# A change to a kernel

A Trainium2 kernel in Tile. Each change is traced through the code before it is run; then its result is given, and at the end why.

## The inputs

From the reference program:

~~~python
D_MODEL = 1024
BATCH = 1
SEQ = 256
DEPTH = 2
D_MIX = D_MODEL
S5_WIDTH = D_MIX // 4
S5_GROUP = 16
S5_NGROUPS = S5_WIDTH // S5_GROUP
S5_STATE = 64
SSD_WIDTH = (3 * D_MIX) // 8
SSD_HEADDIM = 64
SSD_HEADS = SSD_WIDTH // SSD_HEADDIM
SSD_NGROUPS = 2
SSD_STATE = 128
SSD_CHUNK = 128
GDN_WIDTH = D_MIX - S5_WIDTH - SSD_WIDTH
GDN_HEADDIM = 64
GDN_HEADS = GDN_WIDTH // GDN_HEADDIM
GDN_CHUNK = 64
CONV_K = 4
D_FF = 3584
N_EXPERTS = 8
TOP_K = 2
N_DENSE = (DEPTH + 1) // 2
N_MOE = DEPTH // 2
EPS = 1e-6
SSD_CONV_DIM = SSD_WIDTH + 2 * SSD_NGROUPS * SSD_STATE
GDN_CONV_DIM = 3 * GDN_WIDTH
IN_SIZES = (S5_WIDTH, SSD_WIDTH, SSD_CONV_DIM, SSD_HEADS, GDN_CONV_DIM, GDN_WIDTH, GDN_HEADS, GDN_HEADS)
D_IN_PROJ = sum(IN_SIZES)
IN_SPLITS = tuple(sum(IN_SIZES[:i + 1]) for i in range(len(IN_SIZES) - 1))
kernel_name = "hymba_s5_ssd_gdn_moe_trunk"
_first_inputs = setup_inputs
_narrow_inputs = setup_inputs
~~~

The reference program's inputs, by name, type and shape:

~~~text
x: float32 [1, 256, 1024]
norm_mix: float32 [2, 1024]
w_in: float32 [2, 1024, 3090]
w_out: float32 [2, 1024, 1024]
s5_a_re: float32 [2, 16, 64]
s5_a_im: float32 [2, 16, 64]
s5_b_re: float32 [2, 16, 64, 16]
s5_b_im: float32 [2, 16, 64, 16]
s5_c_re: float32 [2, 16, 16, 64]
s5_c_im: float32 [2, 16, 16, 64]
s5_d: float32 [2, 16, 16]
s5_log_step: float32 [2, 16]
s5_w_glu: float32 [2, 256, 256]
s5_norm: float32 [2, 256]
ssd_conv_w: float32 [2, 4, 896]
ssd_conv_b: float32 [2, 896]
ssd_dt_bias: float32 [2, 6]
ssd_a_log: float32 [2, 6]
ssd_d: float32 [2, 6]
ssd_norm: float32 [2, 384]
gdn_conv_w: float32 [2, 4, 1152]
gdn_a_log: float32 [2, 6]
gdn_dt_bias: float32 [2, 6]
gdn_norm: float32 [2, 64]
norm_ffn: float32 [2, 1024]
ff_w_gate: float32 [1, 1024, 3584]
ff_w_up: float32 [1, 1024, 3584]
ff_w_down: float32 [1, 3584, 1024]
moe_router: float32 [1, 1024, 8]
moe_w_gate: float32 [1, 8, 1024, 3584]
moe_w_up: float32 [1, 8, 1024, 3584]
moe_w_down: float32 [1, 8, 3584, 1024]
norm_final: float32 [1024]
~~~

## The kernel

This version passes the check below. Parts that the changes do not touch are left out, as marked.

~~~python
import math
from contextlib import ExitStack, contextmanager
import concourse.bass as bass
import concourse.tile as tile
from concourse import mybir
from concourse._compat import with_exitstack
F32 = mybir.dt.float32
F32R = mybir.dt.float32r
BF = mybir.dt.bfloat16
I32 = mybir.dt.int32
U8 = mybir.dt.uint8
AF = mybir.ActivationFunctionType
OP = mybir.AluOpType
AX = mybir.AxisListType
EPS = 1e-6
D = 1024
S = 256
# ... lines 18 to 35 left out
def tile_hymba_trunk(ctx: ExitStack, tc: tile.TileContext, p: dict, out: bass.AP):
    nc = tc.nc
    const = ctx.enter_context(tc.tile_pool(name="const", bufs=1))
# ... lines 39 to 41 left out
    cur = {}
    class act:
        @staticmethod
        def tile(shape, dt, **kw):
            return cur['p'].tile(shape, dt, **kw)
# ... lines 47 to 54 left out
    def using(pool):
        old = cur['p']
        cur['p'] = pool
        yield
        cur['p'] = old
    @contextmanager
    def stage_pool(name, words, bufs, side="left"):
# ... lines 62 to 68 left out
    V, A, G, T = nc.vector, nc.scalar, nc.gpsimd, nc.tensor
    def ps(tag, name, shape=(128, 512), dt=F32):
        return psum.tile(list(shape), dt, tag=tag, name=name, bufs={"P": 2, "S": 2, "G": 4}[tag])
    col_i = act.tile([128, 128], I32, name="col_i")
    G.iota(col_i, pattern=[[1, 128]], base=0, channel_multiplier=0)
    row_i = act.tile([128, 128], I32, name="row_i")
    G.iota(row_i, pattern=[[0, 128]], base=0, channel_multiplier=1)
    ident = const.tile([128, 128], F32, name="ident")
    V.tensor_tensor(out=ident, in0=col_i, in1=row_i, op=OP.is_equal)
# ... lines 78 to 81 left out
    V.tensor_tensor(out=up_inc, in0=col_i, in1=row_i, op=OP.is_ge)
    lo_str = const.tile([128, 128], F32, name="lo_str")
    V.tensor_tensor(out=lo_str, in0=col_i, in1=row_i, op=OP.is_lt)
    neg_bf = const.tile([128, 128], BF, name="neg_bf")
    V.tensor_scalar(out=neg_bf, in0=lo_str, scalar1=-1e30, scalar2=None, op0=OP.mult)
    iota_f = const.tile([128, 128], F32, name="iota_f")
    V.tensor_scalar(out=iota_f, in0=col_i, scalar1=1, scalar2=None, op0=OP.add)
# ... lines 89 to 95 left out
    V.tensor_tensor(out=xr_i, in0=col_i, in1=row_i, op=OP.bitwise_xor)
    up_str = act.tile([128, 128], I32, name="up_str")
    V.tensor_tensor(out=up_str, in0=col_i, in1=row_i, op=OP.is_gt)
# ... lines 99 to 103 left out
        V.tensor_scalar(out=t_i, in0=xr_i, scalar1=lv, scalar2=None, op0=OP.logical_shift_right)
        V.tensor_scalar(out=t_i, in0=t_i, scalar1=1, scalar2=None, op0=OP.is_equal)
        V.tensor_tensor(out=m, in0=t_i, in1=up_str, op=OP.mult)
        lmask[b] = m
    X = const.tile([128, 2, D], F32, name="X")
# ... lines 109 to 146 left out
        V.tensor_scalar(out=half2, in0=par2[:, :72], scalar1=0.5, scalar2=None, op0=OP.mult)
        columns(rows1, par1[:, 32:114], 82)
        V.tensor_scalar(out=half1[:, 32:112], in0=par1[:, 32:112], scalar1=0.5, scalar2=None, op0=OP.mult)
        V.tensor_scalar(out=half1[:, 112:114], in0=par1[:, 112:114], scalar1=4.0, scalar2=None, op0=OP.mult)
        V.tensor_tensor(out=wr, in0=wr, in1=bc(par1[:, 24:32], NE), op=OP.mult)
# ... lines 152 to 158 left out
    def load(src, k, n, more=None, parts=1):
        slot = cur['ring'][cur['pos'] % len(cur['ring'])]
# ... lines 161 to 172 left out
    def stage(src, on=V):
# ... lines 174 to 182 left out
        A.activation(out=h, in_=src, func=AF.Copy)
        on.tensor_tensor(out=l, in0=src, in1=h.bitcast(F32), op=OP.subtract)
# ... lines 185 to 187 left out
        T.matmul(o, lhsT=lh, rhs=rh, start=start, stop=False)
        T.matmul(o, lhsT=lh, rhs=rl, start=False, stop=False)
        T.matmul(o, lhsT=ll, rhs=rh, start=False, stop=stop)
# ... lines 191 to 193 left out
        V.tensor_scalar(out=y.bitcast(I32), in0=a.bitcast(I32), scalar1=-0.5, scalar2=float(0x5f3759df),
                        op0=OP.mult, op1=OP.add)
        for _ in range(3):
# ... lines 197 to 200 left out
    def exact_exp(o, x, t, q):
        MG = 12582912.0
        V.tensor_scalar(out=t, in0=x, scalar1=1.0 / math.log(2.0), scalar2=MG, op0=OP.mult, op1=OP.add)
        V.tensor_scalar(out=t, in0=t, scalar1=-MG, scalar2=-126.0, op0=OP.add, op1=OP.max)
        V.tensor_scalar(out=t, in0=t, scalar1=127.0, scalar2=None, op0=OP.min)
        c1 = 0.693359375
        V.scalar_tensor_tensor(out=q, in0=t, scalar=-c1, in1=x, op0=OP.mult, op1=OP.add)
        V.scalar_tensor_tensor(out=q, in0=t, scalar=c1 - math.log(2.0), in1=q, op0=OP.mult, op1=OP.add)
        V.tensor_scalar(out=q, in0=q, scalar1=-0.36, scalar2=0.36, op0=OP.max, op1=OP.min)
        V.tensor_scalar(out=o, in0=q, scalar1=1.0 / 40320, scalar2=None, op0=OP.mult)
        for c in (5040, 720, 120, 24, 6, 2, 1):
            V.scalar_tensor_tensor(out=o, in0=o, scalar=1.0 / c, in1=q, op0=OP.add, op1=OP.mult)
        V.tensor_scalar(out=t.bitcast(I32), in0=t, scalar1=127.0, scalar2=2.0 ** 23, op0=OP.add, op1=OP.mult)
        V.scalar_tensor_tensor(out=o, in0=o, scalar=1.0, in1=t, op0=OP.add, op1=OP.mult)
# ... lines 215 to 217 left out
            j = act.tile([128, 512], F32, name="sqj", bufs=1)
            A.activation(out=j, in_=X[:, n, f * 512:f * 512 + 512], func=AF.Square, accum_out=ss[:, f:f + 1])
        a = act.tile([128, 1], F32, name=f"ms{n}")
        V.tensor_tensor(out=a, in0=ss[:, 0:1], in1=ss[:, 1:2], op=OP.add)
        V.tensor_scalar(out=a, in0=a, scalar1=1.0 / D, scalar2=EPS, op0=OP.mult, op1=OP.add)
# ... lines 223 to 227 left out
                j = act.tile([128, 512], F32, name="sqj", bufs=1)
                A.activation(out=j, in_=X[:, n, f * 512:f * 512 + 512], func=AF.Square, accum_out=ss[:, n, f:f + 1])
        a = (pool or act).tile([128, 2], F32, name="msr")
        V.tensor_tensor(out=a, in0=ss[:, :, 0], in1=ss[:, :, 1], op=OP.add)
        V.tensor_scalar(out=a, in0=a, scalar1=1.0 / D, scalar2=EPS, op0=OP.mult, op1=OP.add)
        return a, rsqrt(a, [128, 2], "xr", pool)
    def along(r, pool):
        pb = ps("G", "prb")
# ... lines 236 to 238 left out
        A.activation(out=rB, in_=pb[:, 0:S], func=AF.Copy)
# ... lines 240 to 251 left out
                pt = ps("G", "pthT")
# ... lines 253 to 276 left out
    def s5_small():
# ... lines 278 to 281 left out
        are, aim = par3[:, 0:16], par3[:, 16:32]
# ... lines 283 to 288 left out
        V.tensor_tensor(out=ang, in0=aim, in1=stp, op=OP.mult)
        MG = 12582912.0
        V.tensor_scalar(out=tmp, in0=ang, scalar1=1.0 / (2 * math.pi), scalar2=MG, op0=OP.mult, op1=OP.add)
        V.tensor_scalar(out=tmp, in0=tmp, scalar1=-MG, scalar2=None, op0=OP.add)
        c1 = 6.28125
        c2 = 0.0019350051879882812
# ... lines 295 to 298 left out
        V.tensor_scalar(out=ang, in0=ang, scalar1=PI_, scalar2=-PI_, op0=OP.min, op1=OP.max)
        V.scalar_tensor_tensor(out=tmp2, in0=ang, scalar=-1.0, in1=ang, op0=OP.mult, op1=OP.max)
        V.tensor_scalar(out=tmp2, in0=tmp2, scalar1=-1.0, scalar2=math.pi / 2, op0=OP.mult, op1=OP.add)
        A.activation(out=sn, in_=ang, func=AF.Sin)
        A.activation(out=cs, in_=tmp2, func=AF.Sin)
        ex = t16("ex")
        V.tensor_tensor(out=ex, in0=are, in1=stp, op=OP.mult)
        exact_exp(mag, ex, t16("ext"), t16("exq"))
        V.tensor_tensor(out=s5m4, in0=mag, in1=mag, op=OP.mult)
        V.tensor_tensor(out=s5m4, in0=s5m4, in1=s5m4, op=OP.mult)
        V.memset(s5pre[:, 0, :], 1.0)
        V.memset(s5pim[:, 0, :], 0.0)
        V.tensor_tensor(out=s5pre[:, 1, :], in0=mag, in1=cs, op=OP.mult)
        V.tensor_tensor(out=s5pim[:, 1, :], in0=mag, in1=sn, op=OP.mult)
        V.tensor_tensor(out=den, in0=are, in1=are, op=OP.mult)
        V.tensor_tensor(out=tmp, in0=aim, in1=aim, op=OP.mult)
        V.tensor_tensor(out=den, in0=den, in1=tmp, op=OP.add)
        V.reciprocal(out=den, in_=den)
        fre, fim = s5f[:, 0, :], s5f[:, 1, :]
        V.scalar_tensor_tensor(out=fre, in0=s5pre[:, 1, :], scalar=-1.0, in1=are, op0=OP.add, op1=OP.mult)
        V.tensor_tensor(out=tmp, in0=s5pim[:, 1, :], in1=aim, op=OP.mult)
        V.tensor_tensor(out=fre, in0=fre, in1=tmp, op=OP.add)
        V.tensor_tensor(out=fre, in0=fre, in1=den, op=OP.mult)
# ... lines 322 to 340 left out
        prev = (cs, sn)
        for k in range(1, 8):
# ... lines 343 to 350 left out
            prev = (c, s)
    def s5_prep(l, keep, ET, EB, EC, tag="S"):
# ... lines 353 to 364 left out
        rs = keep.tile([128, 8, 64], F32, name="rs")
# ... lines 366 to 419 left out
        for q in range(2):
            for g in range(2):
                r_ = slice(64 * g, 64 * g + 64)
                A.activation(out=cm[r_, q, :, 1:5, 16 * g:16 * g + 16], in_=cd[r_, q], func=AF.Copy)
                A.activation(out=cm[r_, q, :, 0, 16 * g:16 * g + 16], in_=cT[r_, q], func=AF.Copy,
                             scale=1.0 if q == 0 else -1.0)
# ... lines 426 to 445 left out
    def conv(src, rB, wcols, bias, dst, half=True):
# ... lines 447 to 449 left out
        acc = act.tile([128, S], F32, name="cacc", tag="cacc", bufs=2)
# ... lines 451 to 474 left out
    def proj_tok(src, hT, n_cols, tag, more=None):
        pts = [ps(tag, f"ptok{n}") for n in range(2)]
        for k4 in range(2):
            raw = load(src[512 * k4:512 * k4 + 512, :], 4, n_cols,
                       None if more is None else more[512 * k4:512 * k4 + 512, :])
            for k2 in range(2):
                w3 = stage(raw[:, 2 * k2:2 * k2 + 2, :])
                for n in range(2):
                    for kk in range(2):
                        k = 4 * k4 + 2 * k2 + kk
                        mm3(pts[n][:, :n_cols], tuple(h[:, k, n * 128:n * 128 + 128] for h in hT),
                            tuple(w[:, kk, :] for w in w3), k == 0, k == 7)
        return pts
    @contextmanager
    def s5scope(l):
# ... lines 490 to 492 left out
        with scope(f"s5w{l}", "right") as keep:
            with scope("s5p", "right"):
                *_, w = s5_prep(l, keep, *[{'G': G, 'V': V}[x] for x in S5E])
# ... lines 496 to 503 left out
    def layer_mix(l, pm):
# ... lines 505 to 538 left out
        mark('gate', l)
# ... lines 540 to 542 left out
        for n in range(2):
# ... lines 544 to 546 left out
            A.activation(out=beta[:, n, :], in_=ptz[n][:, 384:390], func=AF.Tanh, scale=rhal[n])
            thz = act.tile([128, 384], F32, name="thz", tag="tz", bufs=1)
            A.activation(out=thz, in_=ptz[n][:, 0:384], func=AF.Tanh, scale=rhal[n])
# ... lines 550 to 554 left out
        for q in range(5):
            wdth = 256 if q < 4 else 128
            raw = load(win[:, C_QKV + 256 * q:C_QKV + 256 * q + wdth], 8, wdth)
            pp = ps("G", "pqkv")
            proj_ch(raw, hT, pp)
            for c in range(wdth // 128):
                ch = 2 * q + c
                conv(pp[:, c * 256:c * 256 + 256], rB, gcols(ch), None, qkv_dst[ch], not SIL[l])
# ... lines 563 to 569 left out
        A.activation(out=e_, in_=e_, func=AF.Exp, scale=-1.0)
# ... lines 571 to 623 left out
        with scope("late", "right"):
# ... lines 625 to 744 left out
            def gdn_out(n):
# ... lines 746 to 751 left out
                V.tensor_reduce(out=mo, in_=tq, axis=AX.X, op=OP.add)
# ... lines 753 to 763 left out
                A.activation(out=mh, in_=v3, func=AF.Identity, scale=half1[:, 112 + l:113 + l])
# ... lines 765 to 810 left out
            with using(pm):
# ... lines 812 to 819 left out
                for c0, wdth, ch0 in ((C_B, 256, 3), (C_C, 256, 5), (C_XS, 256, 0), (C_XS + 256, 128, 2)):
                    raw = load(win[:, c0:c0 + wdth], 8, wdth)
                    pp = ps("P", "pxbc")
                    proj_ch(raw, hT, pp)
                    for c in range(wdth // 128):
                        ch = ch0 + c
                        conv(pp[:, c * 256:c * 256 + 256], rB, scols(ch), half1[:, 88 + l * 7 + ch:89 + l * 7 + ch], dst[ch])
# ... lines 827 to 829 left out
                for n in range(2):
                    tz = act.tile([128, 384], F32, name="tz", tag="tz", bufs=1)
                    A.activation(out=tz, in_=ptz[n][:, 0:384], func=AF.Tanh, scale=rhal[n])
                    V.scalar_tensor_tensor(out=zs_[:, n, :], in0=tz, scalar=1.0, in1=ptz[n][:, 0:384], op0=OP.add, op1=OP.mult)
            with using(pm):
                hscope.__exit__(None, None, None)
            mark('s5p', l)
            with s5scope(l) as s5w:
                mark('s5c', l)
                with scope("s5x", "right") if l == 0 else using(x5):
                    UV = act.tile([128, 8, 64], F32, name="UV", tag="UV")
                    puv = ps("S", "puv")
                    for b in range(4):
                        for i in range(4):
                            T.matmul(puv.rearrange("p (c i j) -> p c i j", c=2, i=4)[32 * b:32 * b + 32, :, i, :],
                                     lhsT=ident[:, 32 * i:32 * i + 32], rhs=UC[:, :, b, :], start=True, stop=True,
                                     tile_position=(0, 32 * b))
# ... lines 847 to 851 left out
                    rc, rs_ = (s5w[x].rearrange("p t j -> p (t j)") for x in ('rc', 'rs'))
# ... lines 853 to 889 left out
                    A.activation(out=y2, in_=y2, func=AF.Tanh, scale=math.sqrt(2.0 / math.pi))
# ... lines 891 to 894 left out
                    for i in range(4):
                        for b in range(4):
                            T.matmul(pyc.rearrange("p (c b j) -> p c b j", c=2, b=4)[32 * i:32 * i + 32, :, b, :],
                                     lhsT=ident[:, 32 * b:32 * b + 32], rhs=g2[:, i::4, :], start=True, stop=True,
                                     tile_position=(0, 32 * i))
# ... lines 900 to 907 left out
                    A.activation(out=tg, in_=pgl, func=AF.Tanh, scale=0.25)
# ... lines 909 to 940 left out
            with scope("ssd"):
                xdt = [act.tile([128, 6, 64], F32, name=f"xdt{n}") for n in range(2)]
                xD = [act.tile([128, 6, 64], F32, name=f"xD{n}") for n in range(2)]
                for n in range(2):
                    px = ps("P", "px")
                    for j in range(3):
                        T.transpose(px[:, j * 128:j * 128 + 128], xT[:, j, n * 128:n * 128 + 128], ident)
                    px3 = px[:, 0:384].rearrange("p (h d) -> p h d", h=6)
# ... lines 949 to 986 left out
                ms = act.tile([128, 4], F32, name="ms")
                for n in range(2):
# ... lines 989 to 1002 left out
                    V.tensor_reduce(out=ms[:, 2 * n:2 * n + 2], in_=tq.rearrange("p (g h) d -> p g (h d)", g=2), axis=AX.X, op=OP.add)
                if raw_x:
                    ge = act.tile([128, 2], F32, name="ge")
                    V.tensor_scalar(out=ge, in0=xa, scalar1=4 * EPS, scalar2=None, op0=OP.mult)
                    V.scalar_tensor_tensor(out=ms.rearrange("p (n g) -> p n g", n=2), in0=ms.rearrange("p (n g) -> p n g", n=2),
                                           scalar=1.0 / 192, in1=bc(ge, 2), op0=OP.mult, op1=OP.add)
                else:
                    V.tensor_scalar(out=ms, in0=ms, scalar1=1.0 / 192, scalar2=4 * EPS, op0=OP.mult, op1=OP.add)
                fs = rsqrt(ms, [128, 4], "fs")
                for n in range(2):
# ... lines 1013 to 1017 left out
                    for j in range(3):
# ... lines 1019 to 1021 left out
                        A.activation(out=mh, in_=src, func=AF.Identity, scale=wc)
# ... lines 1023 to 1029 left out
        accs = [[ps("SP"[n], f"acc{n}{f}") for f in range(2)] for n in range(2)]
        staged = {}
        seq = tuple(range(8))
        raw = {}
        for i, k in enumerate(seq):
            if k not in raw:
                two = k + 1 < 8 and i + 1 < 8 and seq[i + 1] == k + 1
                r = load(wo[128 * k:128 * k + (256 if two else 128), :], 2 if two else 1, 1024)
                for j in range(1 + two):
                    raw[k + j] = r[:, j:j + 1, :]
            staged[k] = stage(raw[k])
            if i < 5:
                order = [(k, n, f) for n in range(2) for f in range(2)]
            elif i == 7:
                order = [(kk, n, f) for n in range(2) for f in range(2) for kk in seq[5:]] if FF[0] else \
                    [(kk, n, f) for n in range(2) for kk in seq[5:] for f in range(2)]
            else:
                continue
            for kk, n, f in order:
                mx = (m5h[:, kk], m5l[:, kk]) if kk < 2 else [(mixs if kk < 5 else mixg)[:, q, (kk - 2) % 3] for q in range(2)]
                mm3(accs[n][f], tuple(m[:, n * 128:n * 128 + 128] for m in mx),
                    tuple(w[:, 0, f * 512:f * 512 + 512] for w in staged[kk]), kk == seq[0], kk == seq[7])
        mark('xadd', l)
        for n in range(2):
            for f in range(2):
                xs = X[:, n, f * 512:f * 512 + 512]
                V.tensor_tensor(out=xs, in0=xs, in1=accs[n][f], op=OP.add)
        mark(None, l)
    def ffn_dense(hT, pt, beside):
        wg, wu, wd = p['ff_w_gate'][0], p['ff_w_up'][0], p['ff_w_down'][0]
        accs = [[ps("PS"[n], f"acc{n}{f}") for f in range(2)] for n in range(2)]
        for m in range(7):
            gh = act.tile([128, 4, S], F32R, name="gh", bufs=2)
            glo = act.tile([128, 4, S], F32R, name="glo", bufs=2)
            for hf in range(2):
                pg, pu = ps("G", "pfg"), ps("G", "pfu")
                pgu = [(pp, load(w[:, m * 512 + hf * 256:m * 512 + hf * 256 + 256], 8, 256)) for pp, w in ((pg, wg), (pu, wu))]
                if FF[2] and m + hf == 0:
                    w3s = [stage(w, on=on) for (_, w), on in zip(pgu, ({0: (V, V), 1: (V, G), 2: (G, G), 3: (G, V)}[FF[3]]))]
                    for q, c, kh in ((0, 0, 0), (1, 0, 0), (0, 0, 1), (0, 1, 0), (0, 1, 1), (1, 0, 1), (1, 1, 0), (1, 1, 1)):
                        for k in range(4 * kh, 4 * kh + 4):
                            mm3(pgu[q][0][:, 256 * c:256 * c + 256], tuple(w[:, k, c * 128:c * 128 + 128] for w in w3s[q]),
                                tuple(h[:, k, :] for h in hT), k == 0, k == 7)
                else:
                    for pp, w in pgu:
                        proj_ch(w, hT, pp)
                if m + hf == 0:
                    with tc.high_priority(offset=FF[5]):
                        with using(pt):
                            _, r = rows_rstd()
# ... lines 1080 to 1085 left out
                hh = gh[:, hf * 2:hf * 2 + 2, :].rearrange("p c s -> p (c s)")
                hl = glo[:, hf * 2:hf * 2 + 2, :].rearrange("p c s -> p (c s)")
# ... lines 1088 to 1092 left out
            for c2 in range(2):
                w3.append(stage(load(wd[m * 512 + c2 * 256:m * 512 + c2 * 256 + 256, :], 2, 1024)))
                if m < 6:
                    order = [(c2 * 2 + cc, n, f) for cc in range(2) for n in range(2) for f in range(2)]
                elif FF[1]:
                    order = [(c, n, f) for n in range(2) for f in range(2) for c in range(4)] if c2 else ()
                else:
                    order = [(c, n, f) for n in range(2) for c in range(4) for f in range(2)] if c2 else ()
# ... lines 1101 to 1104 left out
        for n in range(2):
            for f in range(2):
                xs = X[:, n, f * 512:f * 512 + 512]
                V.scalar_tensor_tensor(out=xs, in0=accs[n][f], scalar=r[:, n:n + 1], in1=xs, op0=OP.mult, op1=OP.add)
    def route(cw, rk, cnt, r):
        caps = act.tile([1, 8], F32, name="caps")
        G.memset(caps, 64.0)
        for e in range(NE):
            if len(GROUPS[e]) > 1:
                G.memset(caps[:, e:e + 1], float(sum(n for _, n in GROUPS[e])))
# ... lines 1115 to 1117 left out
        for n in range(2):
            xT = act.tile([128, 2, 4, 128], F32, name="xT", bufs=2)
            for k4 in range(2):
                pt = ps("G", "ptxT")
                for kk in range(4):
                    k = k4 * 4 + kk
                    T.transpose(pt[:, kk * 128:kk * 128 + 128], X[:, n, k * 128:k * 128 + 128], ident)
                o = xT[:, k4].rearrange("p k s -> p (k s)")
                if k4:
# ... lines 1127 to 1131 left out
        with ExitStack() as st:
            if MO:
                st.enter_context(tc.issue_after(la.ins)), st.enter_context(tc.issue_after(lv.ins))
            _, rr = rows_rstd()
# ... lines 1136 to 1148 left out
        V.tensor_reduce(out=ng, in_=gt, axis=AX.X, op=OP.add)
# ... lines 1150 to 1160 left out
        def rest():
# ... lines 1162 to 1167 left out
            V.tensor_reduce(out=cnt[:, 8:9], in_=over, axis=AX.X, op=OP.max)
# ... lines 1169 to 1175 left out
            V.tensor_reduce(out=den, in_=cw, axis=AX.X, op=OP.add)
            V.reciprocal(out=den, in_=den)
            V.tensor_tensor(out=den, in0=den, in1=r, op=OP.mult)
            V.tensor_tensor(out=cw, in0=cw, in1=bc(den, 8), op=OP.mult)
        return rest
    FEW = 32
# ... lines 1182 to 1191 stand in the diff
        c_ = sum(PLACE[k_][1] for k_ in PLACE)
        for e_, f_ in batch_:
            PLACE[e_, f_] = (sum(v_[1] for v_ in PLACE.values()), dict(GROUPS[e_])[f_])
        BOUNDS.append((c_, sum(v_[1] for v_ in PLACE.values())))
    NCOL = BOUNDS[-1][1]
# ... lines 1197 to 1208 stand in the diff
            slot = cur['ring'][cur['pos'] % len(cur['ring'])]
            cur['pos'] += 1
            v = slot[:, :2048].rearrange("p (k n) -> p k n", k=2)
            src = wd[e][256 * i:256 * i + 256, :].rearrange("(p k) n -> p k n", k=2)
            if e == STEPS[-1][0] and i > 11:
                for k in range(2):
                    nc.sync.dma_start(v[:, k], src[:, k])
# ... lines 1216 to 1231 stand in the diff
        cw = act.tile([128, 2, 8], F32, name="cw")
        rk = act.tile([128, 2, 8], F32, name="rkk")
        cnt = act.tile([1, 10], I32, name="cnt")
        r = act.tile([128, 2], F32, name="r")
        RS = {k: i for i, k in enumerate(PLACE)}
        rsl = act.tile([128, len(RS) + 1], F32, name="rsl")
        G.memset(rsl, 1.0)
        cws = rsl[:, len(RS):]
        xs = act.tile([128, 8, NCOL - 128], F32, name="xs")
        xw = act.tile([128, 8, 256], F32R, name="xw")
        def one_hot(dst, n, e, first, on=G):
            io = iota_f[:, :n].unsqueeze(1).to_broadcast([128, dst.shape[2] // n, n])
            for i in range(2):
# ... lines 1245 to 1252 stand in the diff
            for n in range(2):
                T.transpose(pt[:, n * 128:n * 128 + 128], oh[:, n, :], ident)
            A.activation(out=ot.rearrange("p n s -> p (n s)"), in_=pt, func=AF.Copy)
            return ot
        def rows(e, first=0):
            o, n = PLACE[e, first]
            if n == 128:
# ... lines 1260 to 1268 stand in the diff
            def step(k):
# ... lines 1270 to 1278 stand in the diff
                    A.activation(out=hi, in_=px[:, :128], func=AF.Identity, scale=w)
                    V.scalar_tensor_tensor(out=lo, in0=px[:, :128], scalar=w, in1=hi.bitcast(F32), op0=OP.mult, op1=OP.subtract)
                    c += 128
                o = c - 128 * (c > PLACE[7, 0][0])
                A.activation(out=xs[:, k, o:o + c1 - c], in_=px[:, c - c0:], func=AF.Identity, scale=w)
            return [lambda k=k: step(k) for k in range(8)]
        def slot_scale(o, oh, r=r.unsqueeze(2)):
            m, k = o.shape[0], oh.shape[2]
            pr = ps("G", "prs", (128, 1))[:m]
            for i in range(0, m, k):
                for n in range(2):
# ... lines 1290 to 1302 stand in the diff
                one_hot(od, PLACE[e, first][1], e, first)
# ... lines 1304 to 1335 stand in the diff
                            T.matmul(pgu[q], lhsT=xw[:, k, xo:xo + 128], rhs=part[:, kk],
                                     start=k == 0 and xo == 0 and part is h, stop=k == 7 and part is l)
            def split_down(acc, h2, w, c2, m):
                for cc in range(2):
                    c = c2 * 2 + cc
                    h, l = (x[:, 0] for x in staged(w[:, cc:cc + 1]))
                    for part, q in ((h, 0), (h, 1), (l, 0)):
                        for f in range(2):
                            T.matmul(acc[f], lhsT=h2[:, q, c * 128:c * 128 + 128], rhs=part[:, f * 512:f * 512 + 512],
                                     start=m + c + q == 0 and part is h, stop=m == 6 and c == 3 and part is l)
            def turn_split(sg):
                pt = ps("G", "pmt")
                for c in range(4):
                    T.transpose(pt[:, c * 128:c * 128 + 128], of_block(sg, c), ident)
                h = act.tile([128, 2, 512], F32R, name="ht", tag="y", bufs=3)
# ... lines 1351 to 1365 stand in the diff
                A.activation(out=sg, in_=pgu[0], func=AF.Silu, scale=rs)
                V.tensor_tensor(out=sg, in0=sg, in1=pgu[1], op=OP.mult)
                return sg
# ... lines 1369 to 1375 left out
            def gated(pt, n, tag):
                v = pt[:, 0:8 * n].rearrange("p (c q s) -> p c q s", c=4, q=2)
                h = act.tile([128, 4, n], F32, name="hs", tag=tag)
                A.activation(out=h, in_=v[:, :, 0], func=AF.Silu)
                V.tensor_tensor(out=h, in0=h, in1=v[:, :, 1], op=OP.mult)
                return h
            def turn_half(g, tag):
                pt = ps("G", "pmts")
# ... lines 1384 to 1399 stand in the diff
                    for f in range(2):
                        T.matmul(acc[f], lhsT=h[:, c], rhs=w[:, cc, f * 512:f * 512 + 512], start=m == 0 and c == 0, stop=m == 6 and c == 3)
            def half_down(acc, h, w, c2, m):
                for cc in range(2):
                    c = c2 * 2 + cc
                    for f in range(2):
                        T.matmul(acc[64 * f:64 * f + 64], lhsT=h[:, c, :], rhs=w[:, cc, f * 512:f * 512 + 512],
                                 start=m == 0 and c == 0, stop=m == 6 and c == 3, tile_position=(0, 64 * f), skip_group_check=True)
            def few_down(acc, h, w, c2, m):
                for j in range(4):
                    f, cc = j // 2, j % 2
                    T.matmul(acc[32 * j:32 * j + 32], lhsT=h[:, c2 * 2 + cc, :], rhs=w[:, cc, f * 512:f * 512 + 512],
                             start=m + c2 == 0, stop=m == 6 and c2 == 1, tile_position=(0, 32 * j), skip_group_check=True)
            def put(e, pz, n, f):
                xs = X[:, n, f * 512:f * 512 + 512]
                V.scalar_tensor_tensor(out=xs, in0=pz, scalar=cw[:, n, e:e + 1], in1=xs, op0=OP.mult, op1=OP.add)
            def split(acc, by=None):
                y = act.tile([128, 2, 512], F32R, name="y", tag="y", bufs=3)
                if by is None:
                    A.activation(out=y[:, 0], in_=acc, func=AF.Copy)
                    V.tensor_tensor(out=y[:, 1], in0=acc, in1=y[:, 0].bitcast(F32), op=OP.subtract)
                else:
                    A.activation(out=y[:, 0], in_=acc, func=AF.Identity, scale=by)
                    V.scalar_tensor_tensor(out=y[:, 1], in0=acc, scalar=by, in1=y[:, 0].bitcast(F32), op0=OP.mult, op1=OP.subtract)
                return y
            def final(src, wF):
# ... lines 1426 to 1432 stand in the diff
                V.tensor_scalar(out=a, in0=a, scalar1=1.0 / D, scalar2=EPS, op0=OP.mult, op1=OP.add)
                q = rsqrt(a, [128, 2], "xr")
                for n in range(2):
                    o = act.tile([128, D], F32, name="of", tag="y", bufs=3)
# ... lines 1437 to 1440 left out
            pzs, ots = {}, {}
# ... lines 1442 to 1449 left out
            def put_back(e, wide, halves):
                hy = [(split(a), ot) for a, ot in halves]
                def half(f, yw):
                    for n in range(2):
                        pz = ps("G", "psc")
                        of = [(wide[1][:, n, :], yw[:, q]) for q in range(2)] if wide else []
                        of += [x for y, ot in hy for x in parts_of(y, ot, n, f)]
                        for j, (o, y) in enumerate(of):
                            T.matmul(pz, lhsT=o, rhs=y, start=j == 0, stop=j == len(of) - 1)
# ... lines 1459 to 1463 left out
            def put_wide(e, acc, ot):
                for f in range(2):
                    y = split(acc[f])
                    for n in range(2):
                        pz = ps("G", "psc")
                        for q in range(2):
                            T.matmul(pz, lhsT=ot[:, n, :], rhs=y[:, q], start=q == 0, stop=q == 1)
# ... lines 1471 to 1500 stand in the diff
                                for f in range(2):
# ... lines 1502 to 1545 stand in the diff
                        pzs[n, f] = ps("G", "psc")
                        T.matmul(pzs[n, f], lhsT=ident, rhs=X[:, n, f * 512:f * 512 + 512], start=True, stop=False)
                down(*prev)
# ... lines 1549 to 1555 stand in the diff
                    if m < 7:
                        pp = [[ps("G", "pmg") for q in range(2)] for t in range(nt)]
                        for k2 in range(4):
                            w = take()
                            for t in range(nt):
                                wide_up(pp[t], tiles[t][0], w, k2)
                        sgs = [gate(pp[t], tiles[t][2], f'gs{t}') for t in range(nt)]
                    if m > 0:
                        for c2 in range(2):
                            w = take()
                            for t in range(nt):
                                wide_down(acc[t], hts[t], w, c2, m - 1)
                    if m < 7:
                        hts = [turn(sg) for sg in sgs]
                for t in range(nt):
                    put_wide(e, acc[t], tiles[t][1])
            def general(x0, xt):
                V.tensor_copy(x0, X)
                for e in range(NE):
                    first = more(e, 128, xt[0], x0, 0)
                    n_tok = nc.values_load(cnt[0:1, e:e + 1], min_val=0, max_val=S)
                    with tc.If(n_tok > 128) as c:
                        expert(e, [first, more(e, 128, xt[1], x0)])
                    with c.Else():
                        expert(e, [first])
                final(lambda n, f: X[:, n, f * 512:f * 512 + 512], norm_weight())
            over = nc.values_load(cnt[0:1, 8:9], min_val=0, max_val=S)
            at = cur['pos']
# ... lines 1584 to 1587 left out
            with c.Else():
                cur['ring'], cur['pos'] = ring, at
# ... lines 1590 to 1593 left out
    for l in range(2):
        with scope(f"mix{l}") as pm:
            layer_mix(l, pm)
        if l == 0:
# ... lines 1598 to 1600 left out
            with stage_pool("stgf", 2048, 2, "right"), scope("ffn") as pm, scope("ffnT", "right") as pt:
# ... lines 1602 to 1604 left out
                with scope("s5p", "right") as p5:
                    cur['p'] = pm
                    prep = s5_prep(1, kp, G, G, G, "G")
                    def step():
                        with using(p5):
# ... lines 1610 to 1643 left out
~~~

## The check

Each version is built for the chip and then run in the instruction-level simulator with its race detector on. The run must end, and the outputs must be finite and agree with the reference within bounds. A version can fail by a data race, a semaphore race, a deadlock, NaN or inf, wrong values, a read of memory that it has not written, or a refusal by the build. The simulator fills memory that was never written with NaN and refuses most reads of bytes that still belong to an earlier tile. Tile gives a tile its slot at its first write; tiles of one tag take their slots in the order in which the code first writes them, while other ready work may be reordered; a deadlock over slots is found when the kernel is built.

## Change 1, to the kernel above

~~~diff
--- before.py
+++ after.py
@@ -1182,10 +1182,12 @@
     GROUPS = {e: [(0, 64)] for e in (2, 3, 4, 5, 6)}
     GROUPS.update({e: [(0, 64), (64, FEW)] for e in (0, 1)})
     GROUPS[7] = [(0, 128), (128, FEW)]
-    BESIDE = [(e, m) for e in (3, 4, 5) for m in range(7)]
-    STEPS = [(2, 0), (2, 1), (2, 2), (0, 0), (0, 1), (2, 3), (0, 2), (0, 3), (2, 4), (0, 4), (2, 5), (0, 5), (2, 6), (0, 6)]
-    STEPS += [x for m in range(7) for x in BESIDE[3 * m:3 * m + 1] + [(7, m)] + BESIDE[3 * m + 1:3 * m + 3]]
-    STEPS += [(1, 0), (6, 0), (1, 1), (6, 1), (1, 2), (1, 3), (6, 2), (1, 4), (6, 3), (1, 5), (6, 4), (1, 6), (6, 5), (6, 6)]
+    TWO = [(0, 1), (2, 3), (4, 5), (6,)]
+    BESIDE = [(e, ms) for e in (3, 4, 5) for ms in TWO]
+    STEPS = [(e, ms) for ms in TWO for e in (2, 0)]
+    for i_, x_ in enumerate(BESIDE):
+        STEPS += [x_] + [(7, (m_,)) for m_, at_ in enumerate((0, 1, 2, 4, 5, 6, 8)) if at_ == i_]
+    STEPS += [((1, 6)[j_ == '6'], TWO[i_]) for j_, i_ in zip('16161166', (0, 0, 1, 1, 2, 3, 2, 3))]
     BATCHES = [[(2, 0)], [(7, 0), (7, 128), (0, 0), (0, 64)], [(3, 0), (4, 0), (5, 0), (6, 0), (1, 0), (1, 64)]]
     PLACE, BOUNDS = {}, []
     for batch_ in BATCHES:
@@ -1197,12 +1199,13 @@
     def moe(ring):
         wg, wu, wd = p['moe_w_gate'][0], p['moe_w_up'][0], p['moe_w_down'][0]
         cur['ring'], cur['pos'] = ring, 0
-        def load_up(e, m, k2):
+        def load_up(e, ms, j):
             slot = cur['ring'][cur['pos'] % len(cur['ring'])]
             cur['pos'] += 1
-            v = slot[:, :2048].rearrange("p (k n) -> p k n", k=4)
+            two = len(ms)
+            v = slot[:, :2048].rearrange("p (q k n) -> p q k n", q=2, n=512 * two)
             for q, w in enumerate((wg, wu)):
-                nc.sync.dma_start(v[:, 2 * q:2 * q + 2], w[e][256 * k2:256 * k2 + 256, m * 512:m * 512 + 512]
+                nc.sync.dma_start(v[:, q], w[e][256 // two * j:256 // two * (j + 1), ms[0] * 512:ms[0] * 512 + 512 * two]
                                   .rearrange("(k p) n -> p k n", p=128))
             return v
         def load_down(e, i):
@@ -1216,16 +1219,13 @@
             else:
                 nc.sync.dma_start(v, src)
             return v
-        def ups(e, m):
-            return [lambda k2=k2: load_up(e, m, k2) for k2 in range(4)]
-        def downs(e, m):
-            return [lambda i=i: load_down(e, i) for i in (2 * m, 2 * m + 1)]
         def w_loads(steps):
-            out, prev = [], None
-            for x in steps:
-                out += ups(*x) + (downs(*prev) if prev else [])
-                prev = x
-            return out + downs(*prev)
+            out, prev = [], []
+            for e, ms in list(steps) + [(0, ())]:
+                out += [lambda e=e, ms=ms, j=j: load_up(e, ms, j) for j in range(4 * len(ms))]
+                out += prev
+                prev = [lambda e=e, i=i: load_down(e, i) for m in ms for i in (2 * m, 2 * m + 1)]
+            return out
         def of_block(g, c):
             return g[:, 256 * (c // 2) + c % 2:256 * (c // 2) + 256:2]
         wcol = par1[:, 24:32]
@@ -1245,8 +1245,9 @@
                 on.tensor_scalar(out=dst[:, i].rearrange("p (r n) -> p r n", n=n), in0=io, scalar1=rk[:, i, e:e + 1],
                                 scalar2=-float(first), op0=OP.subtract, op1=OP.is_equal)
         def gather(px, k, oh, src):
-            for n in range(2):
-                T.matmul(px, lhsT=src[:, n, k * 128:k * 128 + 128], rhs=oh[:, n, :], start=n == 0, stop=n == 1)
+            for i, x in enumerate(src):
+                for n in range(2):
+                    T.matmul(px, lhsT=x[:, n, k * 128:k * 128 + 128], rhs=oh[:, n, :], start=i + n == 0, stop=i + n == len(src))
         def turned(oh, **kw):
             ot = act.tile([128, 2, 128], F32R, name="ohT", **kw)
             pt = ps("G", "ptoh", (128, 256))
@@ -1260,9 +1261,11 @@
                 return xw
             o -= 128 * (o > PLACE[7, 0][0])
             return xs[:, :, o:o + n]
-        def take_in(b, on=G, **kw):
+        def take_in(b, on=G, parts=None, **kw):
             c0, c1 = BOUNDS[b]
-            oh = act.tile([128, 2, c1 - c0], F32, name="oh", **kw)
+            oh = act.tile([128, 2, c1 - c0], F32R if parts else F32, name="oh", **kw)
+            src = [X]
+            oh32 = oh.bitcast(F32) if parts else oh
             for e, first in BATCHES[b]:
                 o, n = PLACE[e, first]
                 one_hot(oh[:, :, o - c0:o - c0 + n], n, e, first, on)
@@ -1270,9 +1273,11 @@
                 if k == 7:
                     for e, first in BATCHES[b]:
                         o, n = PLACE[e, first]
-                        slot_scale(rsl[:max(64, n), RS[e, first]:RS[e, first] + 1], oh[:, :, o - c0:o - c0 + n])
+                        slot_scale(rsl[:max(64, n), RS[e, first]:RS[e, first] + 1], oh32[:, :, o - c0:o - c0 + n])
                 px = ps("G", "pxe")[:, :c1 - c0]
-                gather(px, k, oh, X)
+                if parts and k % 4 == 0:
+                    src[:] = parts(k)
+                gather(px, k % 4 if parts else k, oh, src)
                 c, w = c0, wcol[:, k:k + 1]
                 if BATCHES[b][0] == (7, 0):
                     hi, lo = xw[:, k, :128], xw[:, k, 128:]
@@ -1290,13 +1295,15 @@
                     T.matmul(pr[i:i + k], lhsT=oh[:, n], rhs=r[:, n], start=n == 0, stop=n == 1,
                              **(dict(tile_position=(0, i), skip_group_check=True) if k < m else {}))
             A.activation(out=o, in_=pr, func=AF.Copy)
+        pmoe = cur['p']
+        def with_moe(f):
+            with using(pmoe):
+                return f()
         with scope("nrm"):
             ready = [f() for f in w_loads(STEPS)[:len(ring)]]
             rest = route(cw, rk, cnt, r)
-            todo = take_in(0, V)
+            first = with_moe(lambda: take_in(0, V))
             rest()
-            for f in todo:
-                f()
         with scope("experts"):
             def back(e, first=0):
                 od = act.tile([128, 2, 128], F32, name="od", tag="t2_c", bufs=2)
@@ -1304,32 +1311,35 @@
                 def rest():
                     if e == STEPS[-1][0]:
                         slot_scale(cws, od, cw[:, :, e:e + 1])
-                    ots[e, first] = turned(od, tag="ohT", bufs=5)
+                    ots[e, first] = turned(od, tag="ohT", bufs=4)
                 return rest
             def more(e, n, x, x0, first=128):
                 oh = act.tile([128, 2, 128], F32, name="ohm", tag="t2_c", bufs=2)
                 one_hot(oh, n, e, first)
                 for k in range(8):
                     px = ps("G", "pxm", (128, n))
-                    gather(px, k, oh[:, :, :n], x0)
+                    gather(px, k, oh[:, :, :n], [x0])
                     A.activation(out=x[:, k], in_=px, func=AF.Identity, scale=wcol[:, k:k + 1])
                 rs = act.tile([128, 1], F32, name="rs", tag="rs", bufs=2)
                 slot_scale(rs, oh)
-                return x, turned(oh, tag="ohT", bufs=5), rs
+                return x, turned(oh, tag="ohT", bufs=4), rs
             def wide_up(pgu, x, w, k2):
                 for q in range(2):
                     for kk in range(2):
                         k = 2 * k2 + kk
-                        T.matmul(pgu[q], lhsT=x[:, k], rhs=w[:, 2 * q + kk, :], start=k == 0, stop=k == 7)
+                        T.matmul(pgu[q], lhsT=x[:, k], rhs=w[:, q, kk], start=k == 0, stop=k == 7)
             def staged(src):
                 h, l = (act.tile([128, 1024], F32R, name=t, tag=t, bufs=3).rearrange("p (k n) -> p k n", k=src.shape[1])
                         for t in ("his", "los"))
                 A.activation(out=h, in_=src, func=AF.Copy)
                 V.tensor_tensor(out=l, in0=src, in1=h.bitcast(F32), op=OP.subtract)
                 return h, l
+            def split_x(k):
+                h, l = staged(X[:, :, 128 * k:128 * k + 512])
+                return [h, l]
             def split_up(pgu, w, k2):
                 for q in range(2):
-                    h, l = staged(w[:, 2 * q:2 * q + 2])
+                    h, l = staged(w[:, q])
                     for part, xo in ((h, 0), (h, 128), (l, 0)):
                         for kk in range(2):
                             k = 2 * k2 + kk
@@ -1351,15 +1361,13 @@
                 A.activation(out=h[:, 0], in_=pt, func=AF.Copy)
                 V.tensor_tensor(out=h[:, 1], in0=pt, in1=h[:, 0].bitcast(F32), op=OP.subtract)
                 return h
-            def half_up(pp, x, w, k2):
-                for kk in range(2):
-                    k = 2 * k2 + kk
-                    for q in range(2):
-                        T.matmul(pp[64 * q:64 * q + 64], lhsT=x[:, k, :], rhs=w[:, 2 * q + kk, :], start=k == 0, stop=k == 7,
-                                 tile_position=(0, 64 * q), skip_group_check=True)
+            def half_up(pp, x, w, k):
+                for q in range(2):
+                    T.matmul(pp[64 * q:64 * q + 64], lhsT=x[:, k, :], rhs=w[q], start=k == 0, stop=k == 7,
+                             tile_position=(0, 64 * q), skip_group_check=True)
             def few_up(pp, x, w, k2):
                 for j in range(4):
-                    T.matmul(pp[32 * j:32 * j + 32], lhsT=x[:, 2 * k2 + j % 2, :], rhs=w[:, j, :], start=k2 == 0, stop=k2 == 3,
+                    T.matmul(pp[32 * j:32 * j + 32], lhsT=x[:, 2 * k2 + j % 2, :], rhs=w[j % 2][j // 2], start=k2 == 0, stop=k2 == 3,
                              tile_position=(0, 32 * j), skip_group_check=True)
             def gate(pgu, rs, tag):
                 sg = act.tile([128, 512], F32, name="sg", tag=tag)
@@ -1384,16 +1392,16 @@
                 for c in range(4):
                     T.transpose(pt[:, c * 128:c * 128 + 128], of_block(g, c), ident)
                 return gated(pt, 64, tag)
-            def turn_few(g):
+            def turn_few(g, tag):
                 pt = ps("G", "pmtf")
                 for c in range(4):
                     T.transpose(pt[:, c * 128:c * 128 + 128], of_block(g, c), ident)
                 v = pt.rearrange("p (c q j s) -> p (c q) j s", c=4, q=2, j=2)
-                t = act.tile([128, 8 * FEW], F32, name="tf", tag="tf")
+                t = g[:, :8 * FEW]
                 V.tensor_copy(t.rearrange("p (c s) -> p c s", s=FEW), v[:, :, 0])
                 V.tensor_tensor(out=t.rearrange("p (c s) -> p c s", s=FEW), in0=t.rearrange("p (c s) -> p c s", s=FEW),
                                 in1=v[:, :, 1], op=OP.add)
-                return gated(t, FEW, "hf")
+                return gated(t, FEW, tag)
             def wide_down(acc, h, w, c2, m):
                 for cc in range(2):
                     c = c2 * 2 + cc
@@ -1426,7 +1434,7 @@
                 ss = act.tile([128, 2, 2], F32, name="ssf")
                 for n in range(2):
                     for f in range(2):
-                        j = act.tile([128, 512], F32, name="sqj", tag="gsf")
+                        j = act.tile([128, 512], F32, name="sqj", tag="gf0")
                         A.activation(out=j, in_=src(n, f), func=AF.Square, accum_out=ss[:, n, f:f + 1])
                 a = ss[:, :, 0]
                 V.tensor_tensor(out=a, in0=a, in1=ss[:, :, 1], op=OP.add)
@@ -1471,30 +1479,30 @@
                         put(e, pz, n, f)
             def stream(ready):
                 acc, prev, late, turns = {}, None, [], {}
-                two, one = (take_in(b, tag="y", bufs=3) for b in (1, 2))
-                todo = [lambda i=i: [f() for f in two[i:i + 2]] for i in range(0, 8, 2)] + one
+                for f in first:
+                    f()
+                todo = [take_in(b, parts=split_x, tag="y", bufs=3) for b in (1, 2)]
+                todo = [todo[0]] + [todo[1][i:i + 3] for i in (0, 3, 6)]
                 loads = w_loads(STEPS)[len(ready):]
                 ready = list(ready)
                 def take():
                     return ready.pop(0) if ready else loads.pop(0)()
-                def gap():
-                    if todo:
-                        todo.pop(0)()
-                def down(e, m, hs):
+                def down(e, ms, hs):
                     split_ = GROUPS[e][0][1] == 128
-                    if m == 0:
+                    if ms[0] == 0:
                         acc[e] = [ps("P", "macc")] if len(GROUPS[e]) > 1 else [ps("S", "macc")]
                         if split_:
                             acc[e] = [acc[e] + [ps("P", "macc")]]
                         if len(GROUPS[e]) > 1:
                             acc[e].append(ps("PS"[split_], "maccf"))
-                    w = [take(), take()]
-                    for c2 in range(2):
-                        (split_down if split_ else half_down)(acc[e][0], hs[0], w[c2], c2, m)
-                    if len(hs) > 1:
+                    for m, h in zip(ms, hs):
+                        w = [take(), take()]
                         for c2 in range(2):
-                            few_down(acc[e][1], hs[1], w[c2], c2, m)
-                    if (e, m) == STEPS[-1]:
+                            (split_down if split_ else half_down)(acc[e][0], h[0], w[c2], c2, m)
+                        if len(h) > 1:
+                            for c2 in range(2):
+                                few_down(acc[e][1], h[1], w[c2], c2, m)
+                    if (e, ms) == STEPS[-1]:
                         y = split(acc[e][0], cws)
                         for n in range(2):
                             for q in range(2):
@@ -1502,44 +1510,72 @@
                                     o, v = parts_of(y, ots[e, 0], n, f)[q]
                                     T.matmul(pzs[n, f], lhsT=o, rhs=v, start=False, stop=q == 1)
                         final(lambda n, f: pzs[n, f], cur['wF'])
-                    elif m == 6:
+                    elif ms[-1] == 6:
                         assert not todo
-                        of = [(a, ots[e, first]) for a, (first, _) in zip(acc[e], GROUPS[e])]
+                        of = [(a, ots[e, f]) for a, (f, _) in zip(acc[e], GROUPS[e])]
                         late.extend(put_back(e, of[0], of[1:]) if split_ else put_back(e, None, of))
-                for e, m in STEPS:
+                def up(e, ms):
                     split_, few = GROUPS[e][0][1] == 128, len(GROUPS[e]) > 1
-                    rs = [rsl[:, RS[e, first]:RS[e, first] + 1] for first, _ in GROUPS[e]]
-                    pgu = [ps("G", "pmg") for _ in range(1 + split_)]
-                    pgf = ps("G", "pmf") if few else None
+                    rs = [rsl[:, RS[e, f]:RS[e, f] + 1] for f, _ in GROUPS[e]]
+                    pgu = [ps("G", "pmg") for _ in range(1 + split_) for _ in ms]
+                    pgf = [ps("G", "pmf") for _ in ms] if few else None
                     for k4 in range(2):
-                        w = [take(), take()]
-                        for k2 in range(2):
+                        for k2 in (2 * k4, 2 * k4 + 1):
+                            if len(ms) == 2:
+                                w2 = [take(), take()]
+                                w = [[[v[:, q, 0, 512 * i:512 * i + 512] for q in range(2)] for v in w2] for i in range(2)]
+                            else:
+                                v = take()
+                                w = [[[v[:, q, kk] for q in range(2)] for kk in range(2)]]
+                            wf = w if len(ms) == 2 else wf + w if k2 % 2 else w
                             if split_:
-                                split_up(pgu, w[k2], 2 * k4 + k2)
+                                split_up(pgu, v, k2)
                             else:
-                                half_up(pgu[0], rows(e, 0), w[k2], 2 * k4 + k2)
+                                for kk in range(2):
+                                    for i in range(len(ms)):
+                                        half_up(pgu[i], rows(e, 0), w[i][kk], 2 * k2 + kk)
+                            if few and (len(ms) == 2 or k2 % 2):
+                                for i, x in enumerate(wf):
+                                    if len(ms) == 2:
+                                        few_up(pgf[i], rows(e, GROUPS[e][1][0]), x, k2)
+                                    else:
+                                        few_up(pgf[0], rows(e, GROUPS[e][1][0]), x, k2 - 1 + i)
+                    out = []
+                    for i in range(len(ms)):
+                        if split_:
+                            g = gate(pgu, rs[0], "gs0")
+                        else:
+                            g = act.tile([128, 512], F32, name="gs", tag=f"gs{i}")
+                            A.activation(out=g, in_=pgu[i], func=AF.Identity, scale=rs[0])
+                        gf = None
                         if few:
-                            for k2 in range(2):
-                                few_up(pgf, rows(e, GROUPS[e][1][0]), w[k2], 2 * k4 + k2)
-                        if late:
-                            late.pop(0)()
-                    if split_:
-                        g = gate(pgu, rs[0], "gs0")
-                    else:
-                        g = act.tile([128, 512], F32, name="gs", tag="gs0")
-                        A.activation(out=g, in_=pgu[0], func=AF.Identity, scale=rs[0])
-                    if few:
-                        gf = act.tile([128, 512], F32, name="gs", tag="gsf")
-                        V.tensor_scalar(out=gf, in0=pgf, scalar1=rs[1], scalar2=None, op0=OP.mult)
-                    gap()
+                            gf = act.tile([128, 512], F32, name="gs", tag=f"gf{i}")
+                            V.tensor_scalar(out=gf, in0=pgf[i], scalar1=rs[1], scalar2=None, op0=OP.mult)
+                        out.append((g, gf))
+                    return out
+                for e, ms in STEPS:
+                    gs = up(e, ms)
                     if prev:
+                        n_late = len(late)
                         down(*prev)
-                    gap()
+                        for f in late[:n_late]:
+                            f()
+                        del late[:n_late]
+                    if todo:
+                        for f in todo.pop(0):
+                            f()
                     if e in turns:
                         turns.pop(e)()
-                    if 2 <= m < 2 + len(GROUPS[e]):
-                        turns[e] = back(e, GROUPS[e][m - 2][0])
-                    prev = (e, m, [turn_split(g) if split_ else turn_half(g, "hs0")] + ([turn_few(gf)] if few else []))
+                    at = ms[0] // (1 if e == 7 else 2) - 1
+                    if 0 <= at < len(GROUPS[e]):
+                        turns[e] = back(e, GROUPS[e][at][0])
+                    hs = []
+                    for i, (g, gf) in enumerate(gs):
+                        hs.append([turn_split(g) if GROUPS[e][0][1] == 128 else turn_half(g, f"hs{i}")])
+                        if gf is not None:
+                            hs[-1].append(turn_few(gf, f"hf{i}"))
+                    prev = (e, ms, hs)
+                assert not late
                 cur['wF'] = norm_weight()
                 for n in range(2):
                     for f in range(2):
@@ -1549,7 +1585,7 @@
             def expert(e, tiles):
                 nt = len(tiles)
                 acc = [[ps("PS"[t], f"macc{t}{f}") for f in range(2)] for t in range(nt)]
-                rest = w_loads([(e, m) for m in range(7)])
+                rest = w_loads([(e, (m,)) for m in range(7)])
                 def take():
                     return rest.pop(0)()
                 for m in range(8):
~~~

### Trace

1. The hunks, in order.
 - STEPS now holds tuples of m, paired by `TWO`.
 - `load_up` fills one ring slot as [q, k, n], with n 512 or 1024. `w_loads` is rewritten.
 - `gather` takes a list of sources. `take_in` gains `parts`, an F32R `oh` and an F32 view of it.
 - `with_moe` puts batch 0's `oh` in the outer pool, and its steps move into `stream`.
 - `ohT` goes from 5 bufs to 4, and `split_x` is new.
 - `wide_up`, `split_up`, `half_up` and `few_up` index the new layout.
 - `turn_few` writes back into `g`. `sqj` takes tag `gf0`.
 - `stream`, `down` and `up` are rewritten, with tags gs0/1, gf0/1, hs0/1, hf0/1 and up to four G banks. `expert` passes `(m,)`.

2. STEPS by hand. Indices 0 to 7 alternate experts 2 and 0 over (0,1),(2,3),(4,5),(6). Then: 8 (3,01), 9 (7,0), 10 (3,23), 11 (7,1), 12 (3,45), 13 (7,2), 14 (3,6), 15 (4,01), 16 (7,3), 17 (4,23), 18 (7,4), 19 (4,45), 20 (7,5), 21 (4,6), 22 (5,01), 23 (7,6), 24 to 26 expert 5, 27 (1,01), 28 (6,01), 29 (1,23), 30 (6,23), 31 (1,45), 32 (1,6), 33 (6,45), 34 (6,6). Every expert gets m = 0..6 once and ascending.

3. Does each slot cover the right weights? With a pair, `256 // two * j` is 128j for j = 0..7, rows 0 to 1023, and columns `ms[0]*512` plus 1024; the pair (4,5) ends at 3072. A slot is 2·1·1024 = 2048 words. With a single, 256j for j = 0..3 gives 2·2·512 = 2048 words, and m = 6 ends at 3584, which is D_FF.

4. Do takes match loads? `w_loads` emits 4·len(ms) ups, then the previous step's downs; the sentinel `(0, ())` adds no ups and flushes the last downs. `stream` calls `up` (a pair takes 2 slots in each of 4 k2; a single takes 1 in each of 4), then `down(*prev)` with two takes per m. The counts and order agree. `expert` takes 4 ups, then 2 downs of m-1, also in agreement. At most two taken slots await their readers, the same hold as the old `w = [take(), take()]`.

5. Operand indices. Pair: `w[i][kk][q]` is slot kk, projection q, column half i, contraction block 2·k2+kk, matching row block j = 2·k2+kk. Single: `w[0][kk][q]` is `v[:, q, kk]`. `few_up` reads `w[j % 2][j // 2]`, that is kk, q, beside `x[:, 2*k2 + j%2]`. For a single, `wf` holds two entries at k2 = 1 and 3, called with k2-1 and k2: 0,1,2,3. Start comes at 0 and stop at 3, each on its own quadrant of its own bank. The Trainium skill's PSUM page says a `first_mm` matmul clears its bank only in the quadrants written, so the four groups do not clear one another.

6. `gather` flags. One source: start at i+n = 0, stop at 1. Two sources: the sums are 0,1,1,2, so start occurs once and stop once, at 2. `split_x(0)` covers columns 0..511 and `split_x(4)` covers 512..1023; `k % 4` indexes inside the half. `h` and `l` are [128,2,512] F32R and `oh` is F32R holding 0 or 1, so the sum restores X to the precision of the existing split. Output widths are 256 and 352 columns, inside one bank.

7. Is `oh32` a reader of unwritten bytes? It is a view of the same tile, and `one_hot` writes every column of each placed group before any step runs. Batch 1 places 128+32+64+32 = 256 and batch 2 places 5·64+32 = 352, the full widths.

8. Are gathered rows ready in time? Batch 0 runs before the loop, so (2,01) has `xs` and `rsl`. Batch 1 runs at the end of step 0, before (0,01). Batch 2's three chunks run at the ends of steps 1, 2, 3, long before step 8. `assert not todo` is first met in step 7's `down(2,(6,))`. The staged halves held across chunks occupy `his`/`los`, with no expert 7 step before 9; two at most of three.

9. Can G banks deadlock? Expert 0 with a pair takes pgu[0], pgu[1], pgf[0], pgf[1]: all four. Between their first write and the reads into gs/gf, no other G tile is written in code order. Late work, gathers and turns all come after. At the end `pzs` takes four G banks, and the last `down` needs only these.

10. Tag `y`, three bufs. Two `oh` tiles live through step 3. Step 7: one y (expert 2). Step 8: two more (expert 0), three in all, then expert 2's late work frees one. Step 9: late frees the rest before `turn_split` writes. Step 24: `ht` is consumed before `put_back(7)` splits; the left-out tail of `put_back` needs at most one few tile plus two wide ones. Steps 33 and 34: two.

11. `t2_c`, two bufs: experts 3 and 7 overlap at 11, 7 and 4 do not; experts 1 and 6 overlap at 30 and 31, where the pop precedes the new `od`. `ohT`, four bufs: experts 2, 0, 0 at step 7 make three; 7, 7, 4 at step 19 make three; 1, 1, 6 at step 33 make three. Cutting 5 to 4 therefore leaves room.

12. Accumulators. Tag S: expert 2 ends in step 7 and 3 begins in step 9; 7's narrow bank joins in step 10; 4 begins in 16 after 3 ended in 15; 5 begins in 23 after 4 ended in 22. That is two. Tag P: expert 0 ends in 8, 7 begins in 10, its late reads are in 25, and 1 begins in 28.

13. Late and turns. `down(1,(6,))` at step 33 fills `late`; step 34 empties it, so `assert not late` holds. `ots` for expert 6 and `cws` are made at step 33, before the last `down`. `at` gives both groups for experts 0, 1 and 7.

14. `turn_few` overwrites `g[:, :256]` only after four transposes read all of `g` into `pt`; Tile orders that write behind those reads. Each VectorE instruction has one PSUM input. hs0/hs1 and hf0/hf1 are read by `down` before the same step's turn rewrites them.

15. Space. One `ohT` (1 KiB) and `tf` (1 KiB) go; gf1 (2 KiB), hs1 (up to 1 KiB), hf1 (512 B) and batch 0's `oh` (512 B) come. The net is about 2 KiB, and the pool total is not printed.

16. Forecast. No certain fault appears. The riskiest new access is the four-bank G hold in `up` for experts 0 and 1 with a pair, closed by the gs/gf reads that precede any other G write. Left over is the unprinted SBUF total. The version is expected to pass.

Verdict before the run: it passes the check (chance of passing: 86 in 100).

### Result

The version passed the check. It also gave the right result on a Trainium2 chip.

## Why change 1 passed

A near version deadlocked:

~~~text
DeadlockException: Deadlock detected!
Tile tf_16489 (needed by I-16490, InstTensorCopy from kernel.py::1401) is waiting for a slot of tag 't2_c' of pool 'experts' (bufs=2); all of that tag's slots are held by od_16304, od_16473.
If the tiles on a line above must be live at the same time, raise bufs= for their tag or give some of them another tag.
  line 1675, in kernel: with _tile.TileContext(nc, schedule_with_timeline_sim=True) as tc:
~~~

From that version to this one:

~~~diff
--- before.py
+++ after.py
@@ -1188,5 +1188,5 @@
     for i_, x_ in enumerate(BESIDE):
         STEPS += [x_] + [(7, (m_,)) for m_, at_ in enumerate((0, 1, 2, 4, 5, 6, 8)) if at_ == i_]
-    STEPS += [(e, ms) for ms in TWO for e in (1, 6)]
+    STEPS += [((1, 6)[j_ == '6'], TWO[i_]) for j_, i_ in zip('16161166', (0, 0, 1, 1, 2, 3, 2, 3))]
     BATCHES = [[(2, 0)], [(7, 0), (7, 128), (0, 0), (0, 64)], [(3, 0), (4, 0), (5, 0), (6, 0), (1, 0), (1, 64)]]
     PLACE, BOUNDS = {}, []
@@ -1398,5 +1398,5 @@
                     T.transpose(pt[:, c * 128:c * 128 + 128], of_block(g, c), ident)
                 v = pt.rearrange("p (c q j s) -> p (c q) j s", c=4, q=2, j=2)
-                t = act.tile([128, 8 * FEW], F32, name="tf", tag="t2_c", bufs=2)
+                t = g[:, :8 * FEW]
                 V.tensor_copy(t.rearrange("p (c s) -> p c s", s=FEW), v[:, :, 0])
                 V.tensor_tensor(out=t.rearrange("p (c s) -> p c s", s=FEW), in0=t.rearrange("p (c s) -> p c s", s=FEW),
@@ -1576,4 +1576,5 @@
                             hs[-1].append(turn_few(gf, f"hf{i}"))
                     prev = (e, ms, hs)
+                assert not late
                 cur['wF'] = norm_weight()
                 for n in range(2):
~~~

The easiest place to break is `turn_few`. `turns[e] = back(...)` first writes an `od` in tag `t2_c`, two slots, and it stays live until the next step of the same expert pops it. Step 2, (2,(2,3)), makes one; step 3, (0,(2,3)), makes another. Expert 2's is read by `turned` only in step 4.

The near version put `tf` in that tag too, so `turn_few` at step 3 asks for a third slot while both are held. The message names `tf` waiting behind two `od` tiles; that they are this pair, and not those of experts 6 and 1 at (1,(4,5)), is likely. Reordering the tail cannot cure it. Here `t = g[:, :8 * FEW]` needs no slot, and `g` has already been read by the four transposes. The earlier kernel gave `tf` its own tag.

The other two differences guard another thing. In the near order (1,(6,)) is next to last, so `down` fills `late` in the last step, after `n_late = len(late)`, and nothing runs it; expert 1 would be missing from the output (not run). The string `'16161166'` puts that `down` a step earlier, and `assert not late` checks it.

The deciding rule, a tag's live tiles may not exceed its `bufs`, comes from the message.

The trace in hindsight. Steps 11 and 14 decide it: at most two `od` tiles are live, and `turn_few` overwrites `g` after its transposes. Step 13 closes the other risk, `late`. One step is false. Step 10 says "Two `oh` tiles live through step 3"; `todo[0]` is the whole of batch 1 and runs in step 0, so its `oh` is finished there and only batch 2's lives through step 3. The slot bound still holds. Step 10 also leans on the left-out tail of `put_back`, and step 15 on an unprinted pool total; its net of 2 KiB recounts correctly. The pass settles the space doubt and that the `y` slots suffice.

To carry over. When a scratch tile shares a tag with tiles held across interleaved loop steps, count the live ones at the step where two experts overlap. When deferred work is drained one step late, check that its last producer is not in the final step.
